# A change to a kernel

A Trainium2 kernel in raw Bass. Each change is traced through the code before it is run; then its result is given, and at the end why.

## The inputs

From the reference program:

~~~python
D_MODEL = 2048
BATCH = 1
SEQ = 256
DEPTH = 2
D_MIX = D_MODEL
ATT_GROUPS = ((128, 1), (512, 4), (2048, 16))
N_ATT_GROUPS = len(ATT_GROUPS)
ATT_WIDTH = D_MIX // 4
ATT_HEAD_DIM = 64
ATT_HEADS = ATT_WIDTH // ATT_HEAD_DIM
ATT_QKV = N_ATT_GROUPS * ATT_WIDTH
ROT_DIM = ATT_HEAD_DIM // 4
ROPE_THETA = 500000.0
ATT_BLOCK = 128
SGU_WIDTH = D_MIX // 4
SGU_GROUPS = 4
SGU_GROUP_DIM = SGU_WIDTH // SGU_GROUPS
SGU_CHUNK = 128
MLSTM_WIDTH = D_MIX - ATT_WIDTH - SGU_WIDTH
MLSTM_HEADS = 4
MLSTM_HEAD_DIM = MLSTM_WIDTH // MLSTM_HEADS
MLSTM_CHUNK = 128
CONV_WIDTH = 4
LN_EPS = 1e-5
SPLIT_SIZES = (
    ATT_QKV, ATT_QKV, ATT_QKV, ATT_WIDTH,
    SGU_WIDTH, SGU_WIDTH, SGU_WIDTH,
    MLSTM_WIDTH, MLSTM_WIDTH, MLSTM_WIDTH,
    MLSTM_WIDTH, MLSTM_WIDTH,
    MLSTM_HEADS, MLSTM_HEADS,
)
D_IN = sum(SPLIT_SIZES)
kernel_name = 'hybrid_dilated_attn_sgu_mlstm_deepnorm'
F32 = jnp.float32
_drawn_inputs = setup_inputs
def setup_inputs(seed: int = 0) -> dict:
    key = jax.random.key(seed)
    ks = jax.random.split(key, 16)
    beta = (8.0 * DEPTH) ** -0.25
    x = jax.random.normal(ks[0], (BATCH, SEQ, D_MODEL), F32)
    positions = jnp.broadcast_to(jnp.arange(SEQ, dtype=jnp.int32)[None, :], (BATCH, SEQ))
    w_in = jax.random.normal(ks[1], (DEPTH, D_MODEL, D_IN), F32) * D_MODEL ** -0.5
    sgu_ln_g = 1.0 + 0.1 * jax.random.normal(ks[2], (DEPTH, SGU_WIDTH), F32)
    sgu_ln_b = 0.1 * jax.random.normal(ks[3], (DEPTH, SGU_WIDTH), F32)
    w_spatial = jax.random.normal(ks[4], (DEPTH, SGU_GROUPS, SGU_CHUNK, SGU_CHUNK), F32) * SGU_CHUNK ** -0.5
    b_spatial = 1.0 + 0.1 * jax.random.normal(ks[5], (DEPTH, SGU_GROUPS, SGU_CHUNK), F32)
    conv_w = jax.random.normal(ks[6], (DEPTH, CONV_WIDTH, 2 * MLSTM_WIDTH), F32) * CONV_WIDTH ** -0.5
    conv_b = 0.01 * jax.random.normal(ks[7], (DEPTH, 2 * MLSTM_WIDTH), F32)
    b_igate = 0.1 * jax.random.normal(ks[8], (DEPTH, MLSTM_HEADS), F32)
    b_fgate = jnp.linspace(3.0, 6.0, MLSTM_HEADS, dtype=F32)[None, :] + 0.1 * jax.random.normal(ks[9], (DEPTH, MLSTM_HEADS), F32)
    head_norm_g = 1.0 + 0.1 * jax.random.normal(ks[10], (DEPTH, MLSTM_WIDTH), F32)
    w_out = jax.random.normal(ks[11], (DEPTH, D_MIX, D_MODEL), F32) * (D_MIX ** -0.5) * beta
    ln_g = 1.0 + 0.1 * jax.random.normal(ks[12], (DEPTH, D_MODEL), F32)
    ln_b = 0.1 * jax.random.normal(ks[13], (DEPTH, D_MODEL), F32)
    return {'x': x, 'positions': positions, 'w_in': w_in, 'sgu_ln_g': sgu_ln_g, 'sgu_ln_b': sgu_ln_b,
            'w_spatial': w_spatial, 'b_spatial': b_spatial, 'conv_w': conv_w, 'conv_b': conv_b,
            'b_igate': b_igate, 'b_fgate': b_fgate, 'head_norm_g': head_norm_g, 'w_out': w_out,
            'ln_g': ln_g, 'ln_b': ln_b}
def setup_inputs(seed=0):
    import zlib
    import numpy as np
    out = dict(_drawn_inputs(seed))
    spreads = {}
    factors = {'sgu_ln_g': 7.908,
     'sgu_ln_b': 8.0,
     'b_spatial': 5.623,
     'conv_b': 8.0,
     'b_igate': 64.0,
     'head_norm_g': 2.72}
    for name, (base, spread) in spreads.items():
        noise = np.random.default_rng([zlib.crc32(name.encode()), seed]).standard_normal(out[name].shape)
        drawn = base * np.exp(spread * noise) if base else spread * noise
        out[name] = __import__('jax').numpy.asarray(drawn.astype(out[name].dtype))
    for name, factor in factors.items():
        out[name] = (out[name] * factor).astype(out[name].dtype)
    return out
~~~

## The kernel

This version passes the check below. Parts that the changes do not touch are left out, as marked.

~~~python
from contextlib import ExitStack
import concourse.bass as bass
from concourse import mybir
F32, F32R, I32 = mybir.dt.float32, mybir.dt.float32r, mybir.dt.int32
ALU, ACT, AX = mybir.AluOpType, mybir.ActivationFunctionType, mybir.AxisListType
P = 128
DEPTH, SEQ, D = 2, 256, 2048
TT = SEQ // P
KT = D // P
BW = 512
KC = 2
CH = KT // KC
RING = 4
GROUPS, HEADS, HD = 3, 8, 64
DILATION = (1, 4, 16)
WINDOW = (128, 512, 2048)
PAIRS = HEADS // 2
ROT = 8
ROPE_THETA = 500000.0
MH, MD = 4, 256
SG, SGD = 4, 128
NG = 2 * MH
EPS = 1e-5
ALPHA = (2.0 * DEPTH) ** 0.25
SCALE = HD ** -0.5
MSCALE = MD ** -0.5
NEG = -3.0e38
N_PARAMS = 9
AQ, AK, AV, AG, SU, SV, SGATE, MQ, MK, MV, MO, MG = 0, 3, 6, 9, 10, 11, 12, 13, 15, 17, 19, 21
GATES = 23 * BW
N_LOOP = 1
N_SU, N_SV, N_CONV, N_MV, N_MG1, N_SG, N_OUT = 13, 14, 15, 19, 21, 22, 23
NBLK = 27
Q_GATES, Q_SU, Q_SV, Q_CONV, Q_MV, Q_MG1, Q_SG, Q_OUT = 13, 14, 15, 16, 20, 22, 23, 24
QBLK = 28
OUT_ORDER = (0, 1, 4, 5, 6, 7, 2, 3)
XP = D // BW
X_DVE, X_POOL = (3, 4, 5, 5), (0, 0, 1, 3)
class Own:
    def __init__(self, eng, sem):
        self.eng, self.sem, self.n = eng, sem, 0
    def __call__(self, ins):
        self.n += 1
        ins.then_inc(self.sem, 1)
        self.eng.wait_ge(self.sem, self.n)
def hybrid_layers(nc, x, positions, w_in, w_out, gate_bias, sgu_g, sgu_b, w_spatial, b_spatial,
                  conv_w, conv_b, head_g, ln_g, ln_b, out):
    with ExitStack() as ctx:
        def sb(name, shape, dt=F32):
            return ctx.enter_context(nc.sbuf_tensor(name, shape, dt))
        def sem(name):
            return ctx.enter_context(nc.semaphore(name))
# ... lines 53 to 55 left out
        xT_hi = sb("xT_hi", [P, KT, SEQ], F32R)
        xT_lo = sb("xT_lo", [P, KT, SEQ], F32R)
        xres = sb("xres", [P, TT, D])
        mix = sb("mix", [P, TT, D])
# ... lines 60 to 85 left out
        pos_i = sb("pos_i", [P, TT], I32)
# ... lines 87 to 116 left out
        gw_hi, gw_lo = (gw[:, 0:KT * 2 * NG].rearrange("p (k i g) -> p k i g", k=KT, i=2)[:, :, i, :]
                        for i in range(2))
        fold = sb("fold", [2 * NG, NG])
        gprod = z[0:2 * NG, 0, 0, 0:SEQ]
        gtmp = z[0:MH, 0, 1, 0:SEQ]
        grow = arena[0:MH, 7680:8192].rearrange("p (a t) -> p a t", a=2)
        gcum, ga, gmax, gm = (conv_y[0:MH, i // 2, i % 2, :] for i in range(4))
# ... lines 124 to 130 left out
        ps = [ctx.enter_context(nc.psum_tensor(f"ps{i}", [P, BW], F32)) for i in range(8)]
        w_landed = [sem(f"w_landed{i}") for i in range(RING)]
        w_hi_done, w_lo_done = sem("w_hi_done"), sem("w_lo_done")
        w_used = sem("w_used")
        tile1_ps = sem("tile1_ps")
        gates_ps = sem("gates_ps")
        z_act, z_dve = sem("z_act"), sem("z_dve")
        xt_ps, xt_hi, xt_lo = sem("xt_ps"), sem("xt_hi"), sem("xt_lo")
        x_landed = [sem(f"x_landed{i}") for i in range(XP)]
        pos_landed = sem("pos_landed")
        gw_landed, params, lngb_landed = sem("gw_landed"), sem("params"), sem("lngb_landed")
        gw_hi_done, gw_lo_done = sem("gw_hi_done"), sem("gw_lo_done")
        consts, tables = sem("consts"), sem("tables")
        own_dve, own_pool, own_act = sem("own_dve"), sem("own_pool"), sem("own_act")
# ... lines 145 to 161 left out
        mden_ps, mden_done, mnum_ps, h_done = sem("mden_ps"), sem("mden_done"), sem("mnum_ps"), sem("h_done")
        h_root, h_norm = sem("h_root"), sem("h_norm")
        mix_att, mix_ml = sem("mix_att"), sem("mix_ml")
        ln_stats, ln_root, ln_rstd, ln_norm = sem("ln_stats"), sem("ln_root"), sem("ln_rstd"), sem("ln_norm")
        x_dve, x_pool = sem("x_dve"), sem("x_pool")
        stored = sem("stored")
        def used(l, n, c):
            return (l * NBLK + n) * CH + c + 1 + RING
        def taken_act(l, q):
            return l * Q_OUT + q + 2
        def taken_dve(l, q):
            return l * QBLK + q + 3
        spots = iter(range(128))
        def carry_dve():
            at = next(spots)
            return nc.vector.tensor_copy(carried[0:1, at:at + 1], eps[0:1, 0:1])
        def carry_pool():
            at = next(spots)
            nc.gpsimd.tensor_tensor(carried[0:1, at:at + 1], sel[0:1, 0, 0:1], sel[0:1, 0, 0:1], ALU.mult)
        last_out = D // BW - 1
        block = ctx.enter_context(nc.Block())
        @block.sync
        def _(sp):
            sp.dma_start(pos_i[:], positions[0].rearrange("(t p) -> p t", p=P),
                         allow_slow_non_contiguous=True).then_inc(pos_landed, 16)
            for l in range(DEPTH):
                def load(w, n, col, order):
                    for c in range(CH):
                        sp.wait_ge(w_lo_done, (l * NBLK + n) * CH + (c + 1))
                        rows = order[c] * KC * P
                        sp.dma_start(w_raw[:, c % RING],
                                     w[l, rows:rows + KC * P, col:col + BW]
                                     .rearrange("(k p) n -> p k n", p=P)
                                     ).then_inc(w_landed[c % RING], 16)
                plain = tuple(range(CH))
                load(w_in, 0, AG * BW, plain)
                sp.wait_ge(gw_lo_done, l + 1)
                sp.dma_start(gw_raw[:], w_in[l, :, GATES:GATES + NG]
                             .rearrange("(k p) n -> p k n", p=P)).then_inc(gw_landed, 16)
                for g in range(GROUPS):
                    for j, col in enumerate((AQ, AK, AV, MO)):
                        load(w_in, N_LOOP + g * 4 + j, g * BW + col * BW, plain)
                for n, col in ((N_SU, SU), (N_SV, SV), (N_CONV, MQ), (N_CONV + 1, MQ + 1),
                               (N_CONV + 2, MK), (N_CONV + 3, MK + 1), (N_MV, MV), (N_MV + 1, MV + 1),
                               (N_MG1, MG + 1), (N_SG, SGATE)):
                    load(w_in, n, col * BW, plain)
                for i in range(D // BW):
                    load(w_out, N_OUT + i, i * BW, OUT_ORDER)
            for t, i, ready, n in ((1, 0, x_dve, 1), (1, 1, x_dve, 2), (0, 0, x_dve, 3), (1, 2, x_pool, 1),
                                   (0, 1, x_dve, 4), (1, 3, x_pool, 2), (0, 2, x_dve, 5), (0, 3, x_pool, 3)):
                sp.wait_ge(ready, DEPTH * (X_DVE if ready is x_dve else X_POOL)[-1] + n)
                c = slice(i * BW, (i + 1) * BW)
                sp.dma_start(out[0, t * P:(t + 1) * P, c], xres[:, t, c]).then_inc(stored, 16)
            sp.wait_ge(stored, TT * XP * 16)
        @block.tensor
        def _(pe):
            pe.sem_inc(w_used, RING)
            pe.wait_ge(consts, 1)
            for l in range(DEPTH):
                def chunks(n, q, s, c0, c1, order=tuple(range(CH)), tiles=tuple(range(TT))):
                    if c0 == 0:
                        pe.wait_ge(z_dve, taken_dve(l, q - 2))
                        if 2 <= q < Q_OUT + 2:
                            pe.wait_ge(z_act, taken_act(l, q - 2))
                    for c in range(c0, c1):
                        pe.wait_ge(w_lo_done, (l * NBLK + n) * CH + c + 1 + RING)
                        for k in range(KC):
                            for t in tiles:
                                for i, (a, b) in enumerate(((xT_hi, w_hi), (xT_hi, w_lo), (xT_lo, w_hi))):
                                    mm = pe.matmul(ps[2 * s + t][:], a[:, order[c] * KC + k, t * P:(t + 1) * P],
                                                   b[:, c % RING, k], start=(c + k + i == 0),
                                                   stop=(c == CH - 1 and k == KC - 1 and i == 2))
                        mm.then_inc(tile1_ps if tiles == (1,) else w_used, 1)
                def transposes(src, first, order, u, ready=()):
                    for sm, value in ready:
                        pe.wait_ge(sm, value)
                    if u >= 4:
                        pe.wait_ge(xt_lo, l * 2 * CH + first + u - 3)
                    for k in range(KC):
                        for t in range(TT):
                            at = order[u] * KC + k
                            tr = pe.transpose(ps[4 + u % 4][:, (k * TT + t) * P:(k * TT + t + 1) * P],
                                              src[:, t, at * P:(at + 1) * P], ident[:])
                    tr.then_inc(xt_ps, 1)
                def first_block(n, q, src, first, order, u0, ready):
                    for u in range(u0, 4):
                        transposes(src, first, order, u, ready.get(u, ()))
                    for c in range(CH):
                        pe.wait_ge(xt_lo, l * 2 * CH + first + c + 1)
                        chunks(n, q, 0, c, c + 1, order)
                        if c + 4 < CH:
                            transposes(src, first, order, c + 4, ready.get(c + 4, ()))
                first_block(0, 0, xres, 0, tuple(range(CH)), 0, {
                    2 * i: ((x_dve, l * X_DVE[-1] + X_DVE[i]),) +
                           (((x_pool, l * X_POOL[-1] + X_POOL[i]),) if X_POOL[i] else ())
                    for i in range(XP)})
                for g in range(GROUPS):
                    q0 = g * 4 + 1
                    pair = l * (GROUPS * PAIRS) + g * PAIRS
                    qk = l * (GROUPS * 2) + g * 2
                    def head_transposes(which):
                        pe.wait_ge(roped, qk + which + 1)
                        if which == 1:
                            pe.wait_ge(og_act, pair + 1)
                            pe.wait_ge(og_dve, pair + 1)
                        for m in range(PAIRS):
                            for t in range(TT):
                                at = ((m % 2) * TT + t) * P
                                tr = pe.transpose(ps[4 + 2 * which + m // 2][:, at:at + P],
                                                  z[:, which, t, m * P:(m + 1) * P], ident[:])
                        tr.then_inc(qk_ps, 1)
# ... lines 273 to 285 left out
                    def prob_transposes(p):
                        pe.wait_ge(probs, pair + p + 1)
                        pe.wait_ge(og_act, pair + p + 1)
                        pe.wait_ge(og_dve, pair + p + 1)
                        for h in range(2):
                            for i in range(3):
                                tr = pe.transpose(ps[6 + h][:, i * P:(i + 1) * P],
                                                  pr[:, p % 2, h, i * P:(i + 1) * P], ident[:])
                        tr.then_inc(pT_ps, 1)
# ... lines 295 to 401 left out
                def mlstm_scores(h):
                    if h < 2:
                        pe.wait_ge(conv_silu, (l + 1) * 8)
                        pe.wait_ge(conv_done, (l + 1) * 8)
                    else:
                        pe.wait_ge(msc_done, l * MH + h - 1)
                    for cols, s, t0 in ((slice(0, SEQ), 0, 0), (slice(SEQ, 3 * P), 1, P)):
                        for d in range(2):
                            mm = pe.matmul(ps[4 + h % 2][:, cols], qkT[:, 8 + 2 * h + d, s * P:(s + 1) * P],
                                           qkT[:, 2 * h + d, t0:SEQ], start=(d == 0), stop=(d == 1))
                    mm.then_inc(msc_ps, 1)
# ... lines 413 to 424 left out
                for h in range(MH):
# ... lines 426 to 435 left out
                    mm = pe.matmul(o[:, MD:2 * MD], scE[:, h, 2 * P:3 * P], vM[:, 1, v],
                                   start=False, stop=True)
                    mm.then_inc(mnum_ps, 1)
                chunks(N_MG1, Q_MG1, 0, 5, CH)
                chunks(N_SG, Q_SG, 1, 0, 4)
                transposes(mix, CH, OUT_ORDER, 0, ((mden_done, l + 1), (mix_att, l + 1)))
                transposes(mix, CH, OUT_ORDER, 1)
                chunks(N_SG, Q_SG, 1, 4, CH)
                first_block(N_OUT, Q_OUT, mix, CH, OUT_ORDER, 2, {
                    2: ((h_done, (l + 1) * MH), (mix_ml, l + 1)),
                    6: ((z_dve, taken_dve(l, Q_SG)),)})
                for i in range(1, last_out):
                    chunks(N_OUT + i, Q_OUT + i, i % 2, 0, CH, OUT_ORDER)
                last = (N_OUT + last_out, Q_OUT + last_out, last_out % 2)
                chunks(*last, 0, CH - RING, OUT_ORDER)
                for t in (1, 0):
                    chunks(*last, CH - RING, CH, OUT_ORDER, tiles=(t,))
        @block.scalar
        def _(act):
            own = Own(act, own_act)
            A = nc.scalar.activation
            for i in range(XP):
                c = slice(i * BW, (i + 1) * BW)
                act.dma_start(xres[:, :, c], x[0, :, c].rearrange("(t p) n -> p t n", p=P)
                              ).then_inc(x_landed[i], 16)
            act.wait_ge(tables, 1)
            A(sincos[:], ang[:], ACT.Sin).then_inc(tables, 1)
            act.sem_inc(z_act, 1)
            for l in range(DEPTH):
                def split(n, c0, c1):
                    for c in range(c0, c1):
                        act.wait_ge(w_landed[c % RING], ((l * NBLK + n) * (CH // RING) + c // RING + 1) * 16)
                        act.wait_ge(w_used, used(l, n, c - RING))
                        A(w_hi[:, c % RING], w_raw[:, c % RING], ACT.Copy).then_inc(w_hi_done, 1)
                def operand(n, c0, first, order, u0=0, u1=CH):
                    for u in range(u0, u1):
                        if u >= c0:
                            split(n, u, u + 1)
                        act.wait_ge(xt_ps, l * 2 * CH + first + u + 1)
                        A(xT_hi[:, order[u] * KC:(order[u] + 1) * KC, :],
                          ps[4 + u % 4][:].rearrange("p (k t) -> p k t", k=KC), ACT.Copy).then_inc(xt_hi, 1)
                operand(0, 0, 0, tuple(range(CH)))
                split(N_LOOP, 0, RING)
                act.wait_ge(gw_landed, (l + 1) * 16)
                A(gw_hi[:], gw_raw[:], ACT.Copy).then_inc(gw_hi_done, 1)
# ... lines 481 to 484 left out
                    def take(n, s, dst):
                        act.wait_ge(w_used, used(l, n, -1))
                        A(dst, ps[2 * s][:], ACT.Copy).then_inc(z_act, 1)
                    def transposed(which, dst):
                        act.wait_ge(qk_ps, qk + which + 1)
                        A(dst[:, 0:2, :], ps[4 + 2 * which][:].rearrange("p (m t) -> p m t", m=2),
                          ACT.Copy).then_inc(qkT_act, 1)
                    def exponentials(p):
                        act.wait_ge(masked, pair + p + 1)
                        for h in range(2):
                            for t, cols in ((0, slice(0, P)), (1, slice(P, 3 * P))):
                                e = A(pr[:, p % 2, h, cols], pr[:, p % 2, h, cols], ACT.Exp, scale=SCALE,
                                      bias=nmax[:, t, 2 * p + h:2 * p + h + 1],
                                      accum_out=ssum[:, t, 2 * p + h:2 * p + h + 1])
                        e.then_inc(probs, 1)
                    def prob_copy(p):
                        act.wait_ge(pT_ps, pair + p + 1)
                        A(pT[:, 0, :], ps[6][:, 0:3 * P], ACT.Copy).then_inc(pT_act, 1)
                    def output_copy(p):
                        act.wait_ge(pv_done, pair + p + 1)
                        A(og[:, :, 2 * p * HD:(2 * p + 1) * HD],
                          ps[6][:, 3 * P:4 * P].rearrange("p (t c) -> p t c", t=TT), ACT.Copy).then_inc(og_act, 1)
# ... lines 507 to 541 left out
                def take(n, s, dst):
                    act.wait_ge(w_used, used(l, n, -1))
                    A(dst, ps[2 * s][:], ACT.Copy).then_inc(z_act, 1)
# ... lines 545 to 606 left out
                act.wait_ge(z_dve, taken_dve(l, Q_MG1))
                A(mix[:, 1, 3 * BW:4 * BW], mix[:, 1, 3 * BW:4 * BW], ACT.Silu).then_inc(mg_silu, 1)
                split(N_SG, 4, 8)
                operand(N_OUT, RING, CH, OUT_ORDER, 0, 2)
                split(N_OUT, 0, 4)
                operand(N_OUT, RING, CH, OUT_ORDER, 2, 4)
                act.wait_ge(w_used, used(l, N_OUT, -1))
                A(mix[:, 0, BW:2 * BW], ps[2][:], ACT.Silu)
                A(mix[:, 1, BW:2 * BW], ps[3][:], ACT.Silu).then_inc(z_act, 1)
                operand(N_OUT, RING, CH, OUT_ORDER, 4, CH)
                for i in range(1, D // BW):
                    split(N_OUT + i, 0, 8)
                for i, (t, pieces) in enumerate(((1, (2, 3)), (0, (3,)))):
                    act.wait_ge(ln_stats, l * TT + i + 1)
                    A(rstd[:, 0, t, 0:1], mv[:, t, 0, 1:2], ACT.Sqrt, bias=eps[:]).then_inc(ln_root, 1)
                    c = xres[:, t, pieces[0] * BW:D]
                    own(A(c, c, ACT.Identity, bias=nmean[:, t:t + 1], scale=one[:]))
                    act.wait_ge(ln_rstd, l * TT + i + 1)
                    for p in pieces:
                        c = xres[:, t, p * BW:(p + 1) * BW]
                        A(c, c, ACT.Copy, scale=rstd[:, 1, t, 0:1]).then_inc(ln_norm, 1)
        @block.vector
        def _(dve):
            own = Own(dve, own_dve)
            V = nc.vector
# ... lines 632 to 659 left out
            for g in range(GROUPS):
                own(TS(dist_and, dist[:], DILATION[g] - 1, None, ALU.bitwise_and))
                f = TS(masks[:, g, :], dist_and, 0.0, NEG, ALU.not_equal, ALU.mult)
                own(f) if g < GROUPS - 1 else f.then_inc(tables, 1)
            for l in range(DEPTH):
                def split(n, c0, c1):
                    for c in range(c0, c1):
                        dve.wait_ge(w_hi_done, (l * NBLK + n) * CH + c + 1)
                        TTn(w_lo[:, c % RING], w_raw[:, c % RING], w_hi[:, c % RING].bitcast(F32),
                            ALU.subtract).then_inc(w_lo_done, 1)
                def operand(n, c0, first, order, u0=0, u1=CH):
                    for u in range(u0, u1):
                        if u >= c0:
                            split(n, u, u + 1)
                        dve.wait_ge(xt_hi, l * 2 * CH + first + u + 1)
                        k = slice(order[u] * KC, (order[u] + 1) * KC)
                        TTn(xT_lo[:, k, :], ps[4 + u % 4][:].rearrange("p (k t) -> p k t", k=KC),
                            xT_hi[:, k, :].bitcast(F32), ALU.subtract).then_inc(xt_lo, 1)
                def take(n, s, dst):
                    dve.wait_ge(w_used, used(l, n, -1))
                    V.tensor_copy(dst, ps[2 * s + 1][:]).then_inc(z_dve, 1)
                operand(0, 0, 0, tuple(range(CH)))
                split(N_LOOP, 0, RING)
                dve.wait_ge(gw_hi_done, l + 1)
                TTn(gw_lo[:], gw_raw[:], gw_hi[:].bitcast(F32), ALU.subtract).then_inc(gw_lo_done, 1)
# ... lines 685 to 688 left out
                    def transposed(which, dst):
                        dve.wait_ge(qk_ps, qk + which + 1)
                        V.tensor_copy(dst[:, 2:4, :], ps[5 + 2 * which][:].rearrange("p (m t) -> p m t", m=2)
                                      ).then_inc(qkT_dve, 1)
# ... lines 693 to 708 left out
                    def prob_copy(p):
                        dve.wait_ge(pT_ps, pair + p + 1)
                        V.tensor_copy(pT[:, 1, :], ps[7][:, 0:3 * P]).then_inc(pT_dve, 1)
                    def output_copy(p):
                        dve.wait_ge(pv_done, pair + p + 1)
                        V.tensor_copy(og[:, :, (2 * p + 1) * HD:(2 * p + 2) * HD],
                                      ps[7][:, 3 * P:4 * P].rearrange("p (t c) -> p t c", t=TT)).then_inc(og_dve, 1)
# ... lines 716 to 835 left out
                    def at(t):
                        return store[:, 1 + h // 2, t, (h % 2) * MD:(h % 2 + 1) * MD]
# ... lines 838 to 873 left out
                split(N_SG, 3, 4)
                take(N_SG, 0, mix[:, 1, 3 * BW:4 * BW])
                split(N_SG, 4, 8)
                operand(N_OUT, RING, CH, OUT_ORDER, 0, 2)
                split(N_OUT, 0, 4)
                operand(N_OUT, RING, CH, OUT_ORDER, 2, 4)
                dve.wait_ge(z_act, taken_act(l, Q_SG))
                TTn(mix[:, :, BW:2 * BW], mix[:, :, BW:2 * BW], su[:], ALU.mult).then_inc(z_dve, 1)
                operand(N_OUT, RING, CH, OUT_ORDER, 4, CH)
                def residual(i, t):
                    c = xres[:, t, i * BW:(i + 1) * BW]
                    return STT(c, c, ALPHA, ps[2 * (i % 2) + t][:], ALU.mult, ALU.add)
                def statistics(i, t):
                    return V.bn_stats(stats[:, t, i, :], xres[:, t, i * BW:(i + 1) * BW])
                for i in range(last_out):
                    split(N_OUT + i + 1, 0, 4)
# ... lines 890 to 897 left out
                for i, (t, finished, pieces) in enumerate((
# ... lines 899 to 911 left out
                    def centred(c):
                        return STT(xres[:, t, c], xres[:, t, c], mv[:, t, 0, 0:1], lngb[:, 0, c],
                                   ALU.subtract, ALU.mult)
# ... lines 915 to 918 left out
                    for p in range(pieces):
                        if p == 1:
                            own(centred(slice(BW, pieces * BW)))
                        c = slice(p * BW, (p + 1) * BW)
                        STT(xres[:, t, c], xres[:, t, c], rstd[:, 1, t, 0:1], lngb[:, 1, c],
                            ALU.mult, ALU.add).then_inc(x_dve, 1)
        @block.gpsimd
        def _(pool):
            own = Own(pool, own_pool)
            G = nc.gpsimd
# ... lines 929 to 933 left out
                            pattern=[[-1, MH], [0, P]], channel_multiplier=1)
            G.iota(dist[:, 0:P], pattern=[[-1, P]], base=0, channel_multiplier=1)
            G.iota(dist[:, P:3 * P], pattern=[[-1, 2 * P]], base=P, channel_multiplier=1).then_inc(consts, 1)
            for i in range(XP):
                pool.wait_ge(x_landed[i], 16)
                for ready, count in ((x_dve, X_DVE), (x_pool, X_POOL)):
                    n = count[i] - (count[i - 1] if i else 0)
                    if n:
                        pool.sem_inc(ready, n)
            pool.wait_ge(tables, 3)
            for cols, base in ((slice(0, P), 0), (slice(P, 3 * P), P)):
                n = cols.stop - cols.start
# ... lines 946 to 953 left out
            pool.sem_inc(merged, 1)
            pool.sem_inc(og_act, 1)
            for l in range(DEPTH):
                pool.wait_ge(x_dve, (l + 1) * X_DVE[-1])
                carry_pool()
                def load(dst, src):
                    pool.dma_start(dst, src).then_inc(params, 16)
                def row(w, c0, c1):
                    return w[l, c0:c1].partition_broadcast(P)
# ... lines 963 to 982 left out
                        def halves(t):
                            return z[:, which, t, :].rearrange("p (h c) -> p h c", c=HD)
                        def trig(i, t):
                            return sincos[:, i, t, :].unsqueeze(1).to_broadcast([P, HEADS, ROT])
# ... lines 987 to 1008 left out
                    def heads(v, t):
                        return v[:, t, :].rearrange("p (h c) -> p h c", c=HD)
                    def by_head(f, t):
                        return f[:, t, :].unsqueeze(2).to_broadcast([P, HEADS, HD])
# ... lines 1013 to 1066 left out
def kernel(x, positions, w_in, sgu_ln_g, sgu_ln_b, w_spatial, b_spatial, conv_w, conv_b,
# ... lines 1068 to 1070 left out
    from concourse.bass_utils import run_bass_kernel_spmd
    nc = bacc.Bacc("TRN2", target_bir_lowering=False, num_devices=1)
    arrays = {
        "x": x, "positions": positions, "w_in": w_in, "w_out": w_out,
        "gate_bias": np.stack([b_igate, b_fgate], axis=2),
        "sgu_g": sgu_ln_g, "sgu_b": sgu_ln_b,
        "w_spatial": np.transpose(w_spatial, (0, 2, 1, 3)),
# ... lines 1078 to 1083 left out
    args = [nc.dram_tensor(k, v.shape, mybir.dt.from_np(v.dtype), kind="ExternalInput").ap()
            for k, v in arrays.items()]
    out = nc.dram_tensor("out_dram", (1, SEQ, D), F32, kind="ExternalOutput").ap()
# ... lines 1087 to 1090 left out
~~~

## The check

Each version is built for the chip and then run in the instruction-level simulator with its race detector on. The run must end, and the outputs must be finite and agree with the reference within bounds. A version can fail by a data race, a semaphore race, a deadlock, NaN or inf, wrong values, a read of memory that it has not written, or a refusal by the build. The simulator fills memory that was never written with NaN and refuses most reads of bytes that still belong to an earlier tile.

## Change 1, to the kernel above

~~~diff
--- before.py
+++ after.py
@@ -35,7 +35,10 @@
 QBLK = 28
 OUT_ORDER = (0, 1, 4, 5, 6, 7, 2, 3)
 XP = D // BW
-X_DVE, X_POOL = (3, 4, 5, 5), (0, 0, 1, 3)
+X_DVE, X_POOL = 5, 3
+X1 = (("d", 1), ("d", 2), ("p", 1), ("p", 2))
+X0 = (("d", 3), ("d", 4), ("d", 5), ("p", 3))
+UNITS = tuple((c, 1, 2) for c in range(4)) + tuple((c, 0, 1) for c in range(4)) + tuple((c, 0, 2) for c in range(4, 8))
 class Own:
     def __init__(self, eng, sem):
         self.eng, self.sem, self.n = eng, sem, 0
@@ -43,7 +46,7 @@
         self.n += 1
         ins.then_inc(self.sem, 1)
         self.eng.wait_ge(self.sem, self.n)
-def hybrid_layers(nc, x, positions, w_in, w_out, gate_bias, sgu_g, sgu_b, w_spatial, b_spatial,
+def hybrid_layers(nc, x, x_t, positions, w_in, w_out, gate_bias, sgu_g, sgu_b, w_spatial, b_spatial,
                   conv_w, conv_b, head_g, ln_g, ln_b, out):
     with ExitStack() as ctx:
         def sb(name, shape, dt=F32):
@@ -117,6 +120,7 @@
         gw_hi, gw_lo = (gw[:, 0:KT * 2 * NG].rearrange("p (k i g) -> p k i g", k=KT, i=2)[:, :, i, :]
                         for i in range(2))
         fold = sb("fold", [2 * NG, NG])
+        xt_raw = mix[:].rearrange("p a (b t) -> p (a b) t", t=SEQ)
         gprod = z[0:2 * NG, 0, 0, 0:SEQ]
         gtmp = z[0:MH, 0, 1, 0:SEQ]
         grow = arena[0:MH, 7680:8192].rearrange("p (a t) -> p a t", a=2)
@@ -137,6 +141,7 @@
         z_act, z_dve = sem("z_act"), sem("z_dve")
         xt_ps, xt_hi, xt_lo = sem("xt_ps"), sem("xt_hi"), sem("xt_lo")
         x_landed = [sem(f"x_landed{i}") for i in range(XP)]
+        xt_landed = [sem(f"xt_landed{c}") for c in range(CH)]
         pos_landed = sem("pos_landed")
         gw_landed, params, lngb_landed = sem("gw_landed"), sem("params"), sem("lngb_landed")
         gw_hi_done, gw_lo_done = sem("gw_hi_done"), sem("gw_lo_done")
@@ -178,15 +183,20 @@
         def carry_pool():
             at = next(spots)
             nc.gpsimd.tensor_tensor(carried[0:1, at:at + 1], sel[0:1, 0, 0:1], sel[0:1, 0, 0:1], ALU.mult)
+        def xt_first(l):
+            return 0 if l == 0 else (CH + CH) + (l - 1) * (CH + len(UNITS))
+        def mix_first(l):
+            return CH if l == 0 else xt_first(l) + len(UNITS)
         last_out = D // BW - 1
         block = ctx.enter_context(nc.Block())
         @block.sync
         def _(sp):
-            sp.dma_start(pos_i[:], positions[0].rearrange("(t p) -> p t", p=P),
-                         allow_slow_non_contiguous=True).then_inc(pos_landed, 16)
             for l in range(DEPTH):
                 def load(w, n, col, order):
                     for c in range(CH):
+                        if l == 0 and n == 0:
+                            sp.dma_start(xt_raw[:, c * KC:(c + 1) * KC, :], x_t[:, c * KC:(c + 1) * KC, :]
+                                         ).then_inc(xt_landed[c], 16)
                         sp.wait_ge(w_lo_done, (l * NBLK + n) * CH + (c + 1))
                         rows = order[c] * KC * P
                         sp.dma_start(w_raw[:, c % RING],
@@ -209,7 +219,7 @@
                     load(w_out, N_OUT + i, i * BW, OUT_ORDER)
             for t, i, ready, n in ((1, 0, x_dve, 1), (1, 1, x_dve, 2), (0, 0, x_dve, 3), (1, 2, x_pool, 1),
                                    (0, 1, x_dve, 4), (1, 3, x_pool, 2), (0, 2, x_dve, 5), (0, 3, x_pool, 3)):
-                sp.wait_ge(ready, DEPTH * (X_DVE if ready is x_dve else X_POOL)[-1] + n)
+                sp.wait_ge(ready, (DEPTH - 1) * (X_DVE if ready is x_dve else X_POOL) + n)
                 c = slice(i * BW, (i + 1) * BW)
                 sp.dma_start(out[0, t * P:(t + 1) * P, c], xres[:, t, c]).then_inc(stored, 16)
             sp.wait_ge(stored, TT * XP * 16)
@@ -218,7 +228,7 @@
             pe.sem_inc(w_used, RING)
             pe.wait_ge(consts, 1)
             for l in range(DEPTH):
-                def chunks(n, q, s, c0, c1, order=tuple(range(CH)), tiles=tuple(range(TT))):
+                def chunks(n, q, s, c0, c1, order=tuple(range(CH)), tiles=tuple(range(TT)), done=w_used):
                     if c0 == 0:
                         pe.wait_ge(z_dve, taken_dve(l, q - 2))
                         if 2 <= q < Q_OUT + 2:
@@ -231,30 +241,67 @@
                                     mm = pe.matmul(ps[2 * s + t][:], a[:, order[c] * KC + k, t * P:(t + 1) * P],
                                                    b[:, c % RING, k], start=(c + k + i == 0),
                                                    stop=(c == CH - 1 and k == KC - 1 and i == 2))
-                        mm.then_inc(tile1_ps if tiles == (1,) else w_used, 1)
-                def transposes(src, first, order, u, ready=()):
+                        if done is not None:
+                            mm.then_inc(done, 1)
+                def transposes(src, base, order, u, i, t0=0, t1=TT, ready=()):
                     for sm, value in ready:
                         pe.wait_ge(sm, value)
-                    if u >= 4:
-                        pe.wait_ge(xt_lo, l * 2 * CH + first + u - 3)
+                    if i >= 4:
+                        pe.wait_ge(xt_lo, base + i - 3)
                     for k in range(KC):
-                        for t in range(TT):
+                        for t in range(t0, t1):
                             at = order[u] * KC + k
-                            tr = pe.transpose(ps[4 + u % 4][:, (k * TT + t) * P:(k * TT + t + 1) * P],
+                            to = k * (t1 - t0) + t - t0
+                            tr = pe.transpose(ps[4 + i % 4][:, to * P:(to + 1) * P],
                                               src[:, t, at * P:(at + 1) * P], ident[:])
                     tr.then_inc(xt_ps, 1)
-                def first_block(n, q, src, first, order, u0, ready):
+                def out_block(n, q, src, base, order, u0, ready):
                     for u in range(u0, 4):
-                        transposes(src, first, order, u, ready.get(u, ()))
+                        transposes(src, base, order, u, u, ready=ready.get(u, ()))
                     for c in range(CH):
-                        pe.wait_ge(xt_lo, l * 2 * CH + first + c + 1)
+                        pe.wait_ge(xt_lo, base + c + 1)
                         chunks(n, q, 0, c, c + 1, order)
                         if c + 4 < CH:
-                            transposes(src, first, order, c + 4, ready.get(c + 4, ()))
-                first_block(0, 0, xres, 0, tuple(range(CH)), 0, {
-                    2 * i: ((x_dve, l * X_DVE[-1] + X_DVE[i]),) +
-                           (((x_pool, l * X_POOL[-1] + X_POOL[i]),) if X_POOL[i] else ())
-                    for i in range(XP)})
+                            transposes(src, base, order, c + 4, c + 4, ready=ready.get(c + 4, ()))
+                def unit(i):
+                    u, t0, t1 = UNITS[i]
+                    ready = []
+                    for t in range(t0, t1):
+                        if u % 2 == 0:
+                            kind, n = (X0, X1)[t][u // 2]
+                            ready.append((x_dve, (l - 1) * X_DVE + n) if kind == "d"
+                                         else (x_pool, (l - 1) * X_POOL + n))
+                    transposes(xres, xt_first(l), plain, u, i, t0, t1, ready)
+                plain = tuple(range(CH))
+                if l == 0:
+                    pe.sem_inc(xt_ps, CH)
+                    for c in range(CH):
+                        pe.wait_ge(xt_lo, c + 1)
+                        chunks(0, 0, 0, c, c + 1)
+                else:
+                    def of_tile(c, t):
+                        pe.wait_ge(xt_lo, xt_first(l) + (c + 1 if t else c + 5))
+                        chunks(0, 0, 0, c, c + 1, tiles=(t,), done=w_used if t == 0 else None)
+                    unit(2)
+                    of_tile(0, 1)
+                    unit(3)
+                    of_tile(1, 1)
+                    of_tile(2, 1)
+                    unit(4)
+                    of_tile(3, 1)
+                    unit(5)
+                    of_tile(0, 0)
+                    unit(6)
+                    of_tile(1, 0)
+                    unit(7)
+                    of_tile(2, 0)
+                    unit(8)
+                    of_tile(3, 0)
+                    for c in range(4, CH):
+                        if c + 5 < 12:
+                            unit(c + 5)
+                        pe.wait_ge(xt_lo, xt_first(l) + c + 5)
+                        chunks(0, 0, 0, c, c + 1)
                 for g in range(GROUPS):
                     q0 = g * 4 + 1
                     pair = l * (GROUPS * PAIRS) + g * PAIRS
@@ -438,43 +485,67 @@
                     mm.then_inc(mnum_ps, 1)
                 chunks(N_MG1, Q_MG1, 0, 5, CH)
                 chunks(N_SG, Q_SG, 1, 0, 4)
-                transposes(mix, CH, OUT_ORDER, 0, ((mden_done, l + 1), (mix_att, l + 1)))
-                transposes(mix, CH, OUT_ORDER, 1)
+                transposes(mix, mix_first(l), OUT_ORDER, 0, 0, ready=((mden_done, l + 1), (mix_att, l + 1)))
+                transposes(mix, mix_first(l), OUT_ORDER, 1, 1)
                 chunks(N_SG, Q_SG, 1, 4, CH)
-                first_block(N_OUT, Q_OUT, mix, CH, OUT_ORDER, 2, {
+                out_block(N_OUT, Q_OUT, mix, mix_first(l), OUT_ORDER, 2, {
                     2: ((h_done, (l + 1) * MH), (mix_ml, l + 1)),
                     6: ((z_dve, taken_dve(l, Q_SG)),)})
                 for i in range(1, last_out):
                     chunks(N_OUT + i, Q_OUT + i, i % 2, 0, CH, OUT_ORDER)
                 last = (N_OUT + last_out, Q_OUT + last_out, last_out % 2)
                 chunks(*last, 0, CH - RING, OUT_ORDER)
-                for t in (1, 0):
-                    chunks(*last, CH - RING, CH, OUT_ORDER, tiles=(t,))
+                chunks(*last, CH - RING, CH, OUT_ORDER, tiles=(1,), done=tile1_ps)
+                if l == DEPTH - 1:
+                    chunks(*last, CH - RING, CH, OUT_ORDER, tiles=(0,))
+                else:
+                    chunks(*last, CH - RING, CH - 1, OUT_ORDER, tiles=(0,))
+                    transposes(xres, xt_first(l + 1), plain, 0, 0, 1, 2, ((x_dve, l * X_DVE + X1[0][1]),))
+                    transposes(xres, xt_first(l + 1), plain, 1, 1, 1, 2)
+                    chunks(*last, CH - 1, CH, OUT_ORDER, tiles=(0,))
         @block.scalar
         def _(act):
             own = Own(act, own_act)
             A = nc.scalar.activation
-            for i in range(XP):
-                c = slice(i * BW, (i + 1) * BW)
-                act.dma_start(xres[:, :, c], x[0, :, c].rearrange("(t p) n -> p t n", p=P)
-                              ).then_inc(x_landed[i], 16)
+            act.dma_start(pos_i[:], positions[0].rearrange("(t p) -> p t", p=P),
+                          allow_slow_non_contiguous=True).then_inc(pos_landed, 16)
             act.wait_ge(tables, 1)
             A(sincos[:], ang[:], ACT.Sin).then_inc(tables, 1)
             act.sem_inc(z_act, 1)
             for l in range(DEPTH):
-                def split(n, c0, c1):
+                def split(n, c0, c1, l=l):
                     for c in range(c0, c1):
                         act.wait_ge(w_landed[c % RING], ((l * NBLK + n) * (CH // RING) + c // RING + 1) * 16)
                         act.wait_ge(w_used, used(l, n, c - RING))
                         A(w_hi[:, c % RING], w_raw[:, c % RING], ACT.Copy).then_inc(w_hi_done, 1)
-                def operand(n, c0, first, order, u0=0, u1=CH):
+                def operand(base, order, u, i, t0=0, t1=TT):
+                    act.wait_ge(xt_ps, base + i + 1)
+                    A(xT_hi[:, order[u] * KC:(order[u] + 1) * KC, t0 * P:t1 * P],
+                      ps[4 + i % 4][:, 0:KC * (t1 - t0) * P].rearrange("p (k t) -> p k t", k=KC),
+                      ACT.Copy).then_inc(xt_hi, 1)
+                def unit(i):
+                    operand(xt_first(l), range(CH), UNITS[i][0], i, *UNITS[i][1:])
+                def mix_units(u0, u1):
                     for u in range(u0, u1):
-                        if u >= c0:
-                            split(n, u, u + 1)
-                        act.wait_ge(xt_ps, l * 2 * CH + first + u + 1)
-                        A(xT_hi[:, order[u] * KC:(order[u] + 1) * KC, :],
-                          ps[4 + u % 4][:].rearrange("p (k t) -> p k t", k=KC), ACT.Copy).then_inc(xt_hi, 1)
-                operand(0, 0, 0, tuple(range(CH)))
+                        if u >= RING:
+                            split(N_OUT, u, u + 1)
+                        operand(mix_first(l), OUT_ORDER, u, u)
+                if l == 0:
+                    for c in range(CH):
+                        split(0, c, c + 1)
+                        act.wait_ge(xt_landed[c], 16)
+                        A(xT_hi[:, c * KC:(c + 1) * KC, :], xt_raw[:, c * KC:(c + 1) * KC, :], ACT.Copy
+                          ).then_inc(xt_hi, 1)
+                    for i in range(XP):
+                        c = slice(i * BW, (i + 1) * BW)
+                        act.dma_start(xres[:, :, c], x[0, :, c].rearrange("(t p) n -> p t n", p=P)
+                                      ).then_inc(x_landed[i], 16)
+                else:
+                    for i in range(4, 8):
+                        unit(i)
+                    for c in range(4, CH):
+                        split(0, c, c + 1)
+                        unit(c + 4)
                 split(N_LOOP, 0, RING)
                 act.wait_ge(gw_landed, (l + 1) * 16)
                 A(gw_hi[:], gw_raw[:], ACT.Copy).then_inc(gw_hi_done, 1)
@@ -607,15 +678,17 @@
                 act.wait_ge(z_dve, taken_dve(l, Q_MG1))
                 A(mix[:, 1, 3 * BW:4 * BW], mix[:, 1, 3 * BW:4 * BW], ACT.Silu).then_inc(mg_silu, 1)
                 split(N_SG, 4, 8)
-                operand(N_OUT, RING, CH, OUT_ORDER, 0, 2)
+                mix_units(0, 2)
                 split(N_OUT, 0, 4)
-                operand(N_OUT, RING, CH, OUT_ORDER, 2, 4)
+                mix_units(2, 4)
                 act.wait_ge(w_used, used(l, N_OUT, -1))
                 A(mix[:, 0, BW:2 * BW], ps[2][:], ACT.Silu)
                 A(mix[:, 1, BW:2 * BW], ps[3][:], ACT.Silu).then_inc(z_act, 1)
-                operand(N_OUT, RING, CH, OUT_ORDER, 4, CH)
+                mix_units(4, CH)
                 for i in range(1, D // BW):
                     split(N_OUT + i, 0, 8)
+                def next_unit(i):
+                    operand(xt_first(l + 1), range(CH), UNITS[i][0], i, *UNITS[i][1:])
                 for i, (t, pieces) in enumerate(((1, (2, 3)), (0, (3,)))):
                     act.wait_ge(ln_stats, l * TT + i + 1)
                     A(rstd[:, 0, t, 0:1], mv[:, t, 0, 1:2], ACT.Sqrt, bias=eps[:]).then_inc(ln_root, 1)
@@ -625,6 +698,17 @@
                     for p in pieces:
                         c = xres[:, t, p * BW:(p + 1) * BW]
                         A(c, c, ACT.Copy, scale=rstd[:, 1, t, 0:1]).then_inc(ln_norm, 1)
+                    if l < DEPTH - 1:
+                        if t == 1:
+                            split(0, 0, 1, l + 1)
+                            next_unit(0)
+                            next_unit(1)
+                            split(0, 1, 2, l + 1)
+                            split(0, 2, 3, l + 1)
+                        else:
+                            next_unit(2)
+                            next_unit(3)
+                            split(0, 3, 4, l + 1)
         @block.vector
         def _(dve):
             own = Own(dve, own_dve)
@@ -662,23 +746,40 @@
                 f = TS(masks[:, g, :], dist_and, 0.0, NEG, ALU.not_equal, ALU.mult)
                 own(f) if g < GROUPS - 1 else f.then_inc(tables, 1)
             for l in range(DEPTH):
-                def split(n, c0, c1):
+                def split(n, c0, c1, l=l):
                     for c in range(c0, c1):
                         dve.wait_ge(w_hi_done, (l * NBLK + n) * CH + c + 1)
                         TTn(w_lo[:, c % RING], w_raw[:, c % RING], w_hi[:, c % RING].bitcast(F32),
                             ALU.subtract).then_inc(w_lo_done, 1)
-                def operand(n, c0, first, order, u0=0, u1=CH):
+                def operand(base, order, u, i, t0=0, t1=TT):
+                    dve.wait_ge(xt_hi, base + i + 1)
+                    k = slice(order[u] * KC, (order[u] + 1) * KC)
+                    TTn(xT_lo[:, k, t0 * P:t1 * P],
+                        ps[4 + i % 4][:, 0:KC * (t1 - t0) * P].rearrange("p (k t) -> p k t", k=KC),
+                        xT_hi[:, k, t0 * P:t1 * P].bitcast(F32), ALU.subtract).then_inc(xt_lo, 1)
+                def unit(i):
+                    operand(xt_first(l), range(CH), UNITS[i][0], i, *UNITS[i][1:])
+                def mix_units(u0, u1):
                     for u in range(u0, u1):
-                        if u >= c0:
-                            split(n, u, u + 1)
-                        dve.wait_ge(xt_hi, l * 2 * CH + first + u + 1)
-                        k = slice(order[u] * KC, (order[u] + 1) * KC)
-                        TTn(xT_lo[:, k, :], ps[4 + u % 4][:].rearrange("p (k t) -> p k t", k=KC),
-                            xT_hi[:, k, :].bitcast(F32), ALU.subtract).then_inc(xt_lo, 1)
+                        if u >= RING:
+                            split(N_OUT, u, u + 1)
+                        operand(mix_first(l), OUT_ORDER, u, u)
                 def take(n, s, dst):
                     dve.wait_ge(w_used, used(l, n, -1))
                     V.tensor_copy(dst, ps[2 * s + 1][:]).then_inc(z_dve, 1)
-                operand(0, 0, 0, tuple(range(CH)))
+                if l == 0:
+                    for c in range(CH):
+                        split(0, c, c + 1)
+                        k = slice(c * KC, (c + 1) * KC)
+                        dve.wait_ge(xt_hi, c + 1)
+                        TTn(xT_lo[:, k, :], xt_raw[:, k, :], xT_hi[:, k, :].bitcast(F32), ALU.subtract
+                            ).then_inc(xt_lo, 1)
+                else:
+                    for i in range(4, 8):
+                        unit(i)
+                    for c in range(4, CH):
+                        split(0, c, c + 1)
+                        unit(c + 4)
                 split(N_LOOP, 0, RING)
                 dve.wait_ge(gw_hi_done, l + 1)
                 TTn(gw_lo[:], gw_raw[:], gw_hi[:].bitcast(F32), ALU.subtract).then_inc(gw_lo_done, 1)
@@ -874,15 +975,19 @@
                 split(N_SG, 3, 4)
                 take(N_SG, 0, mix[:, 1, 3 * BW:4 * BW])
                 split(N_SG, 4, 8)
-                operand(N_OUT, RING, CH, OUT_ORDER, 0, 2)
+                mix_units(0, 2)
                 split(N_OUT, 0, 4)
-                operand(N_OUT, RING, CH, OUT_ORDER, 2, 4)
+                mix_units(2, 4)
                 dve.wait_ge(z_act, taken_act(l, Q_SG))
                 TTn(mix[:, :, BW:2 * BW], mix[:, :, BW:2 * BW], su[:], ALU.mult).then_inc(z_dve, 1)
-                operand(N_OUT, RING, CH, OUT_ORDER, 4, CH)
+                mix_units(4, CH)
                 def residual(i, t):
+                    if l == 0 and t == (1 if i == last_out else 0):
+                        dve.wait_ge(x_landed[i], 16)
                     c = xres[:, t, i * BW:(i + 1) * BW]
                     return STT(c, c, ALPHA, ps[2 * (i % 2) + t][:], ALU.mult, ALU.add)
+                def next_unit(i):
+                    operand(xt_first(l + 1), range(CH), UNITS[i][0], i, *UNITS[i][1:])
                 def statistics(i, t):
                     return V.bn_stats(stats[:, t, i, :], xres[:, t, i * BW:(i + 1) * BW])
                 for i in range(last_out):
@@ -922,6 +1027,17 @@
                         c = slice(p * BW, (p + 1) * BW)
                         STT(xres[:, t, c], xres[:, t, c], rstd[:, 1, t, 0:1], lngb[:, 1, c],
                             ALU.mult, ALU.add).then_inc(x_dve, 1)
+                        if l < DEPTH - 1 and p == 0:
+                            if t == 1:
+                                split(0, 0, 1, l + 1)
+                                next_unit(0)
+                                next_unit(1)
+                            else:
+                                next_unit(2)
+                                next_unit(3)
+                                split(0, 2, 3, l + 1)
+                    if l < DEPTH - 1:
+                        split(0, 1, 2, l + 1) if t else split(0, 3, 4, l + 1)
         @block.gpsimd
         def _(pool):
             own = Own(pool, own_pool)
@@ -934,12 +1050,6 @@
                             pattern=[[-1, MH], [0, P]], channel_multiplier=1)
             G.iota(dist[:, 0:P], pattern=[[-1, P]], base=0, channel_multiplier=1)
             G.iota(dist[:, P:3 * P], pattern=[[-1, 2 * P]], base=P, channel_multiplier=1).then_inc(consts, 1)
-            for i in range(XP):
-                pool.wait_ge(x_landed[i], 16)
-                for ready, count in ((x_dve, X_DVE), (x_pool, X_POOL)):
-                    n = count[i] - (count[i - 1] if i else 0)
-                    if n:
-                        pool.sem_inc(ready, n)
             pool.wait_ge(tables, 3)
             for cols, base in ((slice(0, P), 0), (slice(P, 3 * P), P)):
                 n = cols.stop - cols.start
@@ -954,7 +1064,8 @@
             pool.sem_inc(merged, 1)
             pool.sem_inc(og_act, 1)
             for l in range(DEPTH):
-                pool.wait_ge(x_dve, (l + 1) * X_DVE[-1])
+                if l:
+                    pool.wait_ge(x_dve, l * X_DVE)
                 carry_pool()
                 def load(dst, src):
                     pool.dma_start(dst, src).then_inc(params, 16)
@@ -1071,7 +1182,9 @@
     from concourse.bass_utils import run_bass_kernel_spmd
     nc = bacc.Bacc("TRN2", target_bir_lowering=False, num_devices=1)
     arrays = {
-        "x": x, "positions": positions, "w_in": w_in, "w_out": w_out,
+        "x": x,
+        "x_t": np.transpose(np.reshape(x, (SEQ, KT, P)), (2, 1, 0)),
+        "positions": positions, "w_in": w_in, "w_out": w_out,
         "gate_bias": np.stack([b_igate, b_fgate], axis=2),
         "sgu_g": sgu_ln_g, "sgu_b": sgu_ln_b,
         "w_spatial": np.transpose(w_spatial, (0, 2, 1, 3)),
~~~

### Trace

1. Hunks in order.
- Constants: `X_DVE, X_POOL = 5, 3`, tables `X1`, `X0`, and twelve `UNITS`.
- Signature and `arrays`: new DRAM input `x_t`.
- `xt_raw`: a view over `mix`. `xt_landed[0..7]`: eight new semaphores.
- `xt_first`, `mix_first`: bases for `xt_ps`, `xt_hi`, `xt_lo`.
- SP: `x_t` loads enter the first load loop, the `pos_i` load leaves, store waits are rescaled.
- PE: `chunks` gets `done`; `transposes` takes a tile range; layer 0 skips transposes; layer 1 block 0 splits by tile; units 0 and 1 move into the end of layer 0. Banks ps0 to ps7.
- ACT: `pos_i` and `xres` loads, direct `xT_hi` in layer 0, early splits and units.
- DVE: the same for `xT_lo` and `w_lo`, plus an `x_landed` wait in `residual`.
- Pool: `x_landed` waits and `sem_inc`s go; the layer wait becomes `l * X_DVE`.

2. Input layout. `np.reshape(x, (SEQ, KT, P))` then `(2, 1, 0)` gives [128, 16, 256] with element x[t, k*128+p]. The old transpose put `xres[:, t, at*P:...]` in the same place. `xt_raw` has a=2, b=8, t=256, so 16 rows of 256. The key order x, x_t, positions, w_in matches the signature.

3. Can something overwrite `xt_raw` early, or read it before the load? ACT has `act.wait_ge(xt_landed[c], 16)`, one semaphore per DMA. DVE reads after `xt_hi >= c+1`, which follows that wait. ACT's `take` into a destination waits `used(l, n, -1)`; the printed copies into `mix` come after block 0, whose last matmul waited `xt_lo >= 8`, so both readers have finished. Whether setup scratch in lines 60 to 116 or 632 to 659 lies over `mix` is left out and stays open.

4. `xres` in layer 0. The loads are now issued by ACT after eight copies. Printed layer 0 readers start at `residual`. It waits `x_landed[i]` at t=0 for i=0,1,2 and at t=1 for i=3. Is that the first tile touched each time? For i=3 the tail goes t=1 first, as `(1, (2, 3)), (0, (3,))` shows. For i<3, lines 890 to 897 are left out. ACT touches `xres` only after `ln_stats`, so behind DVE.

5. Counters. Layer 0: direct operands bring `xt_hi` and `xt_lo` to 8, and `pe.sem_inc(xt_ps, CH)` matches. Mix units run 9 to 16. `xt_first(1)`=16, units reach 28, and `mix_first(1)`=16+12=28. The `sem_inc` precedes every transpose in the PE stream, and the smallest wait on `xt_ps` is 9, so it cannot stand in for a transpose.

6. End of layer 0, PE: tile 1 chunks 4 to 7 (`tile1_ps`), tile 0 chunks 4 to 6, a wait on `x_dve >= 1`, units 0 and 1 into ps4 and ps5, tile 0 chunk 7. Can the wait starve? `x_dve` 1 needs the tile 1 residual, which of the last block's matmuls needs tile 1's only, already issued. The loop handles t=1 before t=0; its inner lines 899 to 911 are partly left out, but chunk 7 of tile 0 is needed for t=0 only. `ln_root` and `ln_norm` of t=1 are made by ACT before its new split. No cycle is visible.

7. Weight ring. ACT `split(0, 0, 1, l + 1)` waits `used(1,0,-4)`=216-4+1+4=217. `w_used` is 4 at the start, and the 213th chunk (index 212, c=4, tile 0) brings it to 217. Tile 1 of that chunk ran earlier. Splits 1 and 2 need 218 and 219, given by c=5 and c=6, both before the PE wait. Split 3 needs 220, chunk 7, and ACT runs it in the t=0 turn. SP loads index 216 after `w_lo_done >= 217`, the low part of index 212, so `w_raw` slot 0 is free.

8. Is `xT` overwritten while in use? Units 0 to 3 write columns 128:256 only. PE still reads columns 0:128 for tile 0 chunk 7, and tile 1 matmuls precede the transposes. By the Trainium skill's TensorE page, matmuls start and complete in program order, so `xt_ps` covers them. Unit 4, the first to write columns 0:128, follows chunk 7. Disjoint bytes for units 0 to 3 against tile 0's chunk 7, order in the other cases.

9. Layer 1 trips. `unit(2)` waits `x_dve >= 2` (tile 1 piece 1) and uses ps6. `of_tile(0,1)`: `xt_lo >= 17`, `w_lo_done >= 221`; DVE provides both in its t=1 turn. `unit(3)` uses ps7. `of_tile(1,1)`: 18 and 222, from `split(0, 1, 2, l + 1)` at that turn's end. `of_tile(2,1)`: 19 and 223. DVE does `next_unit(2)`, `next_unit(3)`, `split(0,2,3)`; unit 3 is issued before `of_tile(2,1)`, so no loop. ACT has already done hi split 2 in its t=1 turn. `unit(4)` waits `x_dve >= 3` and `xt_lo >= 17` for ps4. `of_tile(3,1)` needs 20, from DVE `next_unit(3)`, and 224, from DVE `split(0,3,4)` behind ACT `split(0,3,4)`.

10. Middle and last trips. `of_tile(0,0)` waits 21, unit 4, and raises `w_used` to 221. `unit(8)` waits `x_dve` 5, `x_pool` 1 and `xt_lo` 21, before `of_tile(3,0)`. ACT `split(0,4,5)` needs exactly 221, then unit 8. For c=4: unit 9, `xt_lo >= 25`, w_lo 225. For c=5, unit 10 waits `x_pool` 3 and 2, which cover pieces 3 of tiles 0 and 1. For c=6, unit 11. For c=7, `xt_lo >= 28`. ACT and DVE issue split 4, unit 8 through split 7, unit 11, in the same sequence.

11. Banks. ps4 and ps5 before units 0 and 1 were last read for mix units 4 and 5, and PE waited all eight `xt_lo` of the block. ps0 and ps1 in layer 1: `z_dve >= taken_dve(1,-2)`=28-2+3=29, equal to `taken_dve(0,26)`, the previous user of that pair. Each tile has its own bank, so `start` at c=0 for ps1 and later for ps0 clears only its own. `transposes` packs `to = k*(t1-t0)+t-t0`, and the readers take 256 columns as (k=2, t=128): the layouts agree.

12. Does losing Pool's waits uncover anything? The `x_landed` waits ordered `xres` reads, now in `residual`. `pool.wait_ge(x_dve, 5)` at l=1 still follows layer 0's last DVE piece, since the old bias of 5 has gone. SP stores wait 5+n and 3+n in layer 1, consistent with that. Other left-out users of `X_DVE` cannot be judged.

13. Same-engine neighbours on DVE: after the p=0 STT the inserted ops touch `w_lo` and `xT_lo`; for p=1 `own(centred(...))` still waits before its STT. The subtractions read one PSUM tensor and one SBUF tensor, or two SBUF tensors, legal for VectorE. Each `x_t` DMA spans 128 partitions, HBM to SBUF.

14. Weighing. No printed line gives a race, cycle or wrong index. The riskiest access is unit 0's write to `xT_hi[:, 0:2, 128:256]` during layer 0's last block, closed by the tile 1 matmuls standing before the transpose that raises `xt_ps`. Next is `xt_raw` over `mix`, where left-out setup could still overlap as a data race. The forecast is a pass.

Verdict before the run: it passes the check (chance of passing: 83 in 100).

### Result

The version passed the check.

## Why change 1 passed

A near version failed with a data race:

~~~text
RaceCondition: Single-core race (core 0)
READ(xres) without proper synchronization with prior op WRITE(xres) that updates x_landed3 to 16, but this READ only waited on x_landed3 >= 0. The prior op is SDMA packets on HWDGE queue of Activation (qActDynamicHW) engines 0,1,2,3,4,5,6,7,8,9,10,11,12,13,14,15 (#4 on engine 0).
Prior Instruction I-7884 : ACT DMACopy out=[dt.float32@xres_set+1536:[[4096, 128], [2048, 2], [1, 512]]] in=[dt.float32@x_dram_set+1536:[[2048, 128], [262144, 2], [1, 512]]] queue=qActDynamicHW mode=Copy oob_is_err=True cce_op=AluOpType.bypass single_packet=False ant_dge_precooked=True  update:S[x_landed3]+=16
[cut]
~~~

From that version to this one:

~~~diff
--- before.py
+++ after.py
@@ -983,5 +983,5 @@
                 mix_units(4, CH)
                 def residual(i, t):
-                    if l == 0 and t == 0:
+                    if l == 0 and t == (1 if i == last_out else 0):
                         dve.wait_ge(x_landed[i], 16)
                     c = xres[:, t, i * BW:(i + 1) * BW]
~~~

The easiest place to break was the first touch of `xres` in layer 0. The change drops Pool's `pool.wait_ge(x_landed[i], 16)` and its `sem_inc`s, so DVE's `residual` must itself wait for each of the four loads before it reads. Each load fills both tiles of one column piece, so one wait per piece is enough only if it stands at the tile that DVE handles first. For the last piece the order turns: `enumerate(((1, (2, 3)), (0, (3,))))` on ACT and `for t in (1, 0)` in the old PE code show tile 1 first. The line `if l == 0 and t == (1 if i == last_out else 0):` puts the wait there.

The near version had `t == 0` for every piece. Its message names `x_landed3`, a READ of `xres` that "only waited on x_landed3 >= 0", and the ACT DMA at `xres_set+1536`, column 3*512. That is piece 3; the reader is not named, but is likely the tile 1 residual, which ran before the tile 0 wait. Pieces 0 to 2 use the same wait in both versions; their loop lines are left out, and the pass fits tile 0 first.

The deciding rule, that a DMA's data has landed only once its semaphore has its full 16, is in the Trainium skill's DMA page.

On a chip. No chip run of this version is shown, and a pass in the simulator leaves that open.

The trace in hindsight. The forecast was right. Step 4 decided it: it matched the wait to the first tile touched, and left pieces 0 to 2 open because their loop lines are left out. The result settles that doubt, and in the simulator those of steps 3, 6 and 12: setup scratch over `mix`, the tail's left-out lines, other users of `X_DVE`. Recounted: 217 for split 0, 29 for `taken_dve(1, -2)`, bases 16 and 28. The last step called unit 0's write to `xT_hi` the riskiest access; the near run shows that the `x_landed` wait was the fragile one, closed in step 4.

To carry over. When a change moves a DMA wait from one shared place into a per-tile helper, check for every piece, the last one with its reversed tile order included, that the wait stands at the tile touched first.
